# A change to a kernel

A Trainium2 kernel in Tile. Each change is traced through the code before it is run; then its result is given, and at the end why.

## The reference

~~~python
import math
import jax, jax.numpy as jnp
from jax import lax
import numpy as np
D_MODEL = 1024
BATCH = 1
SEQ = 256
DEPTH = 2
CHUNK = 64
N_META = 16
SSM_WIDTH = D_MODEL // 2
SSM_GROUP = 16
N_SSM_GROUPS = SSM_WIDTH // SSM_GROUP
SSM_STATE = 64
HEAD_DIM = 64
ATTN_HEADS = (D_MODEL // 2) // HEAD_DIM
ATTN_WIDTH = ATTN_HEADS * HEAD_DIM
Q_BLOCK = 128
D_FF = 2816
N_BRANCH = 2
RMS_EPS = 1e-6
DT_MIN, DT_MAX = 1e-3, 1e-1
IN_WIDTH = SSM_WIDTH + 3 * ATTN_WIDTH + ATTN_HEADS + N_BRANCH * D_MODEL
kernel_name = "hybrid_s5_fox_macaron_meta"
def rmsnorm(x, g):
    xf = x.astype(jnp.float32)
    y = xf * lax.rsqrt(jnp.mean(xf * xf, axis=-1, keepdims=True) + RMS_EPS)
    return (y * g.astype(jnp.float32)).astype(x.dtype)
def swiglu(h, w_gate, w_up, w_down):
    return (jax.nn.silu(h @ w_gate) * (h @ w_up)) @ w_down
def _complex_combine(left, right):
    a1r, a1i, b1r, b1i = left
    a2r, a2i, b2r, b2i = right
    return (a2r * a1r - a2i * a1i,
            a2r * a1i + a2i * a1r,
            a2r * b1r - a2i * b1i + b2r,
            a2r * b1i + a2i * b1r + b2i)
def s5_mixer(u, a_re, a_im, log_dt, b_re, b_im, c_re, c_im, d_skip, w_glu):
    f32 = jnp.float32
    bsz, L, _ = u.shape
    ug = u.astype(f32).reshape(bsz, L, N_SSM_GROUPS, SSM_GROUP)
    dt = jnp.exp(log_dt.astype(f32))[:, None]
    lam_re = a_re.astype(f32)
    lam_im = a_im.astype(f32)
    mag = jnp.exp(lam_re * dt)
    ab_re = mag * jnp.cos(lam_im * dt)
    ab_im = mag * jnp.sin(lam_im * dt)
    den = lam_re * lam_re + lam_im * lam_im
    n_re = ab_re - 1.0
    coef_re = (n_re * lam_re + ab_im * lam_im) / den
    coef_im = (ab_im * lam_re - n_re * lam_im) / den
    bu_re = jnp.einsum('blgc,gpc->blgp', ug, b_re.astype(f32))
    bu_im = jnp.einsum('blgc,gpc->blgp', ug, b_im.astype(f32))
    bb_re = coef_re * bu_re - coef_im * bu_im
    bb_im = coef_re * bu_im + coef_im * bu_re
    a_r = jnp.broadcast_to(ab_re, bb_re.shape)
    a_i = jnp.broadcast_to(ab_im, bb_im.shape)
    _, _, h_re, h_im = lax.associative_scan(_complex_combine, (a_r, a_i, bb_re, bb_im), axis=1)
    y = (jnp.einsum('blgp,gcp->blgc', h_re, c_re.astype(f32))
         - jnp.einsum('blgp,gcp->blgc', h_im, c_im.astype(f32))
         + d_skip.astype(f32).reshape(N_SSM_GROUPS, SSM_GROUP) * ug)
    y = jax.nn.gelu(y.reshape(bsz, L, SSM_WIDTH)).astype(u.dtype)
    z = y @ w_glu
    return z[..., :SSM_WIDTH] * jax.nn.sigmoid(z[..., SSM_WIDTH:])
def forgetting_attention(q, k, v, f_logit):
    L = q.shape[1]
    log_f = jax.nn.log_sigmoid(f_logit.astype(jnp.float32))
    cum = jnp.cumsum(log_f, axis=1).transpose(0, 2, 1)
    scale = HEAD_DIM ** -0.5
    outs = []
    for start in range(0, L, Q_BLOCK):
        end = min(start + Q_BLOCK, L)
        qb = q[:, start:end]
        kb = k[:, :end]
        vb = v[:, :end]
        s = jnp.einsum('bqhd,bkhd->bhqk', qb, kb).astype(jnp.float32) * scale
        s = s + cum[:, :, start:end, None] - cum[:, :, None, :end]
        causal = jnp.arange(end)[None, :] <= jnp.arange(start, end)[:, None]
        s = jnp.where(causal, s, -jnp.inf)
        p = jax.nn.softmax(s, axis=-1)
        outs.append(jnp.einsum('bhqk,bkhd->bqhd', p.astype(v.dtype), vb))
    return jnp.concatenate(outs, axis=1)
def setup_inputs(seed: int = 0) -> dict:
    key = jax.random.key(seed)
    ks = iter(jax.random.split(key, 40))
    f32 = jnp.float32
    def nrm(shape, scale):
        return jax.random.normal(next(ks), shape, f32) * scale
    def gain(shape):
        return 1.0 + nrm(shape, 0.02)
    G, P, C = N_SSM_GROUPS, SSM_STATE, SSM_GROUP
    x = jax.random.normal(next(ks), (BATCH, SEQ, D_MODEL), f32)
    meta = nrm((N_META, D_MODEL), 1.0)
    g_ffn1 = gain((DEPTH, D_MODEL))
    w1_gate = nrm((DEPTH, D_MODEL, D_FF), D_MODEL ** -0.5)
    w1_up = nrm((DEPTH, D_MODEL, D_FF), D_MODEL ** -0.5)
    w1_down = nrm((DEPTH, D_FF, D_MODEL), D_FF ** -0.5)
    g_mix = gain((DEPTH, D_MODEL))
    w_in = nrm((DEPTH, D_MODEL, IN_WIDTH), D_MODEL ** -0.5)
    b_gate = nrm((DEPTH, N_BRANCH * D_MODEL), 0.02)
    b_f = 2.0 + nrm((DEPTH, ATTN_HEADS), 0.5)
    n_idx = jnp.arange(P, dtype=f32)
    ssm_a_re = -0.5 + nrm((DEPTH, G, P), 0.01)
    ssm_a_im = math.pi * n_idx + nrm((DEPTH, G, P), 0.01)
    ssm_log_dt = jax.random.uniform(next(ks), (DEPTH, G), f32,
                                    minval=math.log(DT_MIN), maxval=math.log(DT_MAX))
    ssm_b_re = nrm((DEPTH, G, P, C), (2.0 * C) ** -0.5)
    ssm_b_im = nrm((DEPTH, G, P, C), (2.0 * C) ** -0.5)
    ssm_c_re = nrm((DEPTH, G, C, P), (2.0 * P) ** -0.5 * 4.0)
    ssm_c_im = nrm((DEPTH, G, C, P), (2.0 * P) ** -0.5 * 4.0)
    ssm_d = nrm((DEPTH, SSM_WIDTH), 1.0)
    w_glu = nrm((DEPTH, SSM_WIDTH, 2 * SSM_WIDTH), SSM_WIDTH ** -0.5)
    w_br_a = nrm((DEPTH, SSM_WIDTH, D_MODEL), SSM_WIDTH ** -0.5)
    w_br_b = nrm((DEPTH, ATTN_WIDTH, D_MODEL), ATTN_WIDTH ** -0.5)
    w_o = nrm((DEPTH, D_MODEL, D_MODEL), D_MODEL ** -0.5)
    g_ffn2 = gain((DEPTH, D_MODEL))
    w2_gate = nrm((DEPTH, D_MODEL, D_FF), D_MODEL ** -0.5)
    w2_up = nrm((DEPTH, D_MODEL, D_FF), D_MODEL ** -0.5)
    w2_down = nrm((DEPTH, D_FF, D_MODEL), D_FF ** -0.5)
    g_final = gain((D_MODEL,))
    return {"x": x, "meta": meta,
            "g_ffn1": g_ffn1, "w1_gate": w1_gate, "w1_up": w1_up, "w1_down": w1_down,
            "g_mix": g_mix, "w_in": w_in, "b_gate": b_gate, "b_f": b_f,
            "ssm_a_re": ssm_a_re, "ssm_a_im": ssm_a_im, "ssm_log_dt": ssm_log_dt,
            "ssm_b_re": ssm_b_re, "ssm_b_im": ssm_b_im, "ssm_c_re": ssm_c_re, "ssm_c_im": ssm_c_im,
            "ssm_d": ssm_d, "w_glu": w_glu, "w_br_a": w_br_a, "w_br_b": w_br_b, "w_o": w_o,
            "g_ffn2": g_ffn2, "w2_gate": w2_gate, "w2_up": w2_up, "w2_down": w2_down,
            "g_final": g_final}
def reference(x, meta, g_ffn1, w1_gate, w1_up, w1_down, g_mix, w_in, b_gate, b_f,
              ssm_a_re, ssm_a_im, ssm_log_dt, ssm_b_re, ssm_b_im, ssm_c_re, ssm_c_im,
              ssm_d, w_glu, w_br_a, w_br_b, w_o, g_ffn2, w2_gate, w2_up, w2_down, g_final):
    bsz = x.shape[0]
    h = jnp.concatenate([jnp.broadcast_to(meta[None].astype(x.dtype), (bsz, N_META, D_MODEL)), x], axis=1)
    L = h.shape[1]
    o_u = 0
    o_q = o_u + SSM_WIDTH
    o_k = o_q + ATTN_WIDTH
    o_v = o_k + ATTN_WIDTH
    o_f = o_v + ATTN_WIDTH
    o_g = o_f + ATTN_HEADS
    for l in range(DEPTH):
        h = h + 0.5 * swiglu(rmsnorm(h, g_ffn1[l]), w1_gate[l], w1_up[l], w1_down[l])
        n = rmsnorm(h, g_mix[l])
        z = n @ w_in[l]
        u = z[..., o_u:o_q]
        q = z[..., o_q:o_k].reshape(bsz, L, ATTN_HEADS, HEAD_DIM)
        k = z[..., o_k:o_v].reshape(bsz, L, ATTN_HEADS, HEAD_DIM)
        v = z[..., o_v:o_f].reshape(bsz, L, ATTN_HEADS, HEAD_DIM)
        f_logit = z[..., o_f:o_g] + b_f[l]
        gates = jax.nn.sigmoid(z[..., o_g:] + b_gate[l])
        y_a = s5_mixer(u, ssm_a_re[l], ssm_a_im[l], ssm_log_dt[l], ssm_b_re[l], ssm_b_im[l],
                       ssm_c_re[l], ssm_c_im[l], ssm_d[l], w_glu[l])
        y_b = forgetting_attention(q, k, v, f_logit).reshape(bsz, L, ATTN_WIDTH)
        merged = gates[..., :D_MODEL] * (y_a @ w_br_a[l]) + gates[..., D_MODEL:] * (y_b @ w_br_b[l])
        h = h + merged @ w_o[l]
        h = h + 0.5 * swiglu(rmsnorm(h, g_ffn2[l]), w2_gate[l], w2_up[l], w2_down[l])
    return rmsnorm(h[:, N_META:], g_final)
_drawn_inputs = setup_inputs
def setup_inputs(seed=0):
    import zlib
    import numpy as np
    out = dict(_drawn_inputs(seed))
    spreads = {}
    factors = {'g_ffn1': 4.446,
     'g_mix': 5.09,
     'b_gate': 8.0,
     'ssm_a_re': 8.0,
     'g_ffn2': 5.161,
     'g_final': 2.793}
    for name, (base, spread) in spreads.items():
        noise = np.random.default_rng([zlib.crc32(name.encode()), seed]).standard_normal(out[name].shape)
        drawn = base * np.exp(spread * noise) if base else spread * noise
        out[name] = __import__('jax').numpy.asarray(drawn.astype(out[name].dtype))
    for name, factor in factors.items():
        out[name] = (out[name] * factor).astype(out[name].dtype)
    return out
~~~

## The kernel

This version passes the check below. Parts that the changes do not touch are left out, as marked.

~~~python
import numpy as np
import concourse.bacc as bacc
import concourse.bass as bass
import concourse.tile as tile
from concourse import bass_utils, mybir
F32 = mybir.dt.float32
F32R = mybir.dt.float32r
I32 = mybir.dt.int32
AF = mybir.ActivationFunctionType
ALU = mybir.AluOpType
AX = mybir.AxisListType
PSUM = bass.MemoryType.PSUM
P = 128
D = 1024
KD = D // P
SEQ = 256
NMETA = 16
T = SEQ + NMETA
DFF = 2816
NF = DFF // P
DEPTH = 2
HEADS = 8
HD = 64
NJ = 16
TS = T // 2
EPS = 1e-6
LEAD = 4
RAW = 4
SMALL = 200
# ... lines 30 to 39 stand in the diff
MASKED = -float(2.0 ** 100)
O_U, O_Q, O_K, O_V, O_F, O_G = 0, 512, 1024, 1536, 2048, 2056
MAGIC = 12582912.0
TOKB = ((0, NMETA), (NMETA, P), (NMETA + P, P))
PCOL = {}
def _pcols():
    n = 0
    for name, w in (("g1", KD), ("gm", KD), ("g2", KD), ("bg", 16), ("bf", 1), ("d", 4)):
        for l in range(DEPTH):
            PCOL[name, l] = n
            n += w
    PCOL["gf", 0] = n
    n += KD
    for name in ("are", "aim", "ldt"):
        PCOL[name, 0] = n
# ... lines 55 to 65 stand in the diff
    blocks, where, off = [], [], 0
    for i, w in enumerate(units):
        if i > 4 and blocks and blocks[-1][1] + w <= BLOCK:
            blocks[-1][1] += w
        else:
            blocks.append([off, w])
        where.append((len(blocks) - 1, blocks[-1][1] - w, w))
        off += w
    return blocks, where, off
BLOCKS, WHERE, NCOL = plan()
class Slots:
    def __init__(self, pool, tag, n, shape):
        self.pool, self.tag, self.shape = pool, tag, shape
        self.free, self.held, self.count = list(range(n)), {}, 0
    def take(self, dt=F32):
        i = self.free.pop(0)
        self.count += 1
        t = self.pool.tile(self.shape, dt, tag=f"{self.tag}{i}", name=f"{self.tag}{i}_{self.count}", bufs=1)
        self.held[id(t)] = (i, t)
        return t
    def give(self, *tiles):
        for t in tiles:
            self.free.append(self.held.pop(id(t))[0])
# ... lines 89 to 95 left out
    def give(self):
        self.slots.give(*self.t)
class Weights:
    def __init__(self, nc, pool, dram):
        self.nc, self.pool, self.dram = nc, pool, dram
        self.raw, self.part = {}, {}
# ... lines 102 to 106 left out
        t = self.pool.tile([P, BLOCK], F32, tag="raw", name=f"raw{self.nb}", bufs=RAW)
        src = self.dram[off * P : (off + w) * P].rearrange("(p n) -> p n", p=P)
        self.nc.sync.dma_start(t[:, :w], src)
        self.raw[self.nb] = t
        self.nb += 1
    def high(self, parts=1):
# ... lines 113 to 119 left out
        hi = self.pool.tile([P, D], F32R, tag="wh", name=f"wh{i}", bufs=LEAD + 1)
# ... lines 121 to 124 left out
    def low(self, parts=1):
# ... lines 126 to 129 left out
        hi, r = self.part[i]
        lo = self.pool.tile([P, D], F32R, tag="wl", name=f"wl{i}", bufs=LEAD)
# ... lines 132 to 136 left out
    def take(self):
        hi, lo = self.part.pop(self.nu)
        self.nu += 1
        return hi, lo
def body(tc, nc, ins, out):
    v, s, pe = nc.vector, nc.scalar, nc.tensor
    with (
        tc.tile_pool(name="const", bufs=1) as cp,
        tc.tile_pool(name="w", bufs=1) as wp,
        tc.tile_pool(name="m4", bufs=1) as mp,
        tc.tile_pool(name="tmp", bufs=1) as tp,
        tc.tile_pool(name="ps", bufs=1, space=PSUM) as pp,
        tc.tile_pool(name="b2", bufs=1, space=PSUM) as bp,
        tc.manual_schedule(),
    ):
        names = iter(range(10**6))
        halves = Slots(mp, "m", 17, [P, 4, T])
        banks = Slots(pp, "ps", 6, [P, 512])
        temps = Slots(tp, "t", 6, [P, T])
        bank, tmp = banks.take, temps.take
        def big(n, dt=F32):
            return Tiles(halves, n, dt)
        def buf(tag, bufs, shape, dt=F32):
            return tp.tile(shape, dt, tag=tag, name=f"{tag}{next(names)}", bufs=bufs)
        W = Weights(nc, wp, ins["wts"])
        h = cp.tile([P, KD, T], F32, name="h")
        par = cp.tile([P, NPAR], F32, name="par")
        con = cp.tile([P, NCONST], F32, name="con")
        nc.scalar.dma_start(par, ins["par"])
        for d in range(0, KD, 2):
            nc.sync.dma_start(h[:, d : d + 2], ins["hT"][:, d : d + 2])
# ... lines 168 to 174 stand in the diff
        v.memset(eps, EPS)
        s.activation(buf("nbf", 2, [P, 1]), eps, AF.Copy, scale=eps)
        acc = cp.tile([P, T], F32, name="acc")
        rstd = cp.tile([P, T], F32, name="rstd")
        def pc(name, l, i=0, n=1):
            c = PCOL[name, l] + i
            return par[:, c : c + n]
        state = {"tick": 0, "bg": None, "credit": 0.0, "budget": FFN_BUDGET}
        queue, tails, mids = [], [], []
        tail = tails.append
        def later(n, fn):
            queue.append((state["tick"] + n, fn))
        def due(limit):
            while True:
                for i, (t, fn) in enumerate(queue):
                    if t <= limit:
                        queue.pop(i)
                        fn()
# ... lines 193 to 201 stand in the diff
                    state["bg"] = g = None
                elif c < 0:
                    return
                else:
                    state["credit"] -= c
        def tick():
            state["tick"] += 1
            pump = not state.pop("pumped", False)
            if pump:
                W.high()
# ... lines 212 to 218 stand in the diff
            due(10**9)
            while tails:
# ... lines 221 to 242 stand in the diff
                if i == 0:
                    W.high()
                    W.low()
                    state["pumped"] = True
            for ps, hi, lo, c0 in specs:
                unit(ps, hi, lo, c0, range(early, kts), xh, xl, 0, t0, False, True, l0)
        def split(hi, lo, x, then=None, when=None):
            s.copy(hi, x)
            def low():
                v.tensor_sub(lo, x, hi.bitcast(F32))
                if then is not None:
                    then()
            if when is None:
                later(1, low)
            else:
                when(low)
        def norm_in(d, gname, l, hh, hl, t0):
            x, g = h[:, d, t0:], pc(gname, l, d)
            a, b = hh(d)[:, t0:], hl(d)[:, t0:]
            s.activation(a, x, AF.Copy, scale=g)
            def low():
                v.scalar_tensor_tensor(b, x, g, a.bitcast(F32), ALU.mult, ALU.subtract)
            later(1, low)
        def square(d, t0):
            q = acc if d == 0 else tmp()
            s.activation(q[:, t0:], h[:, d, t0:], AF.Square)
            def add():
# ... lines 270 to 283 left out
        def ffn(hh, hl, t0, finish, opening=None, closing=None):
# ... lines 285 to 330 left out
                def e(ps=ps, d=d):
                    t = tmp()
                    v.tensor_mul(t[:, t0:], ps[:, :n], rstd[:, t0:])
                    banks.give(ps)
                    v.scalar_tensor_tensor(h[:, d, t0:], t[:, t0:], 0.5, h[:, d, t0:], ALU.mult, ALU.add)
                    temps.give(t)
                    finish(d)
# ... lines 338 to 542 left out
        def ssm_branch(l, uh, ul, yr, t0, ready):
            n = T - t0
            def bu(j):
                pb = bp.tile([P, 2, 512], F32, tag="b2", name=f"bu{next(names)}")
                m, q = divmod(j, 4)
                rows = slice(32 * q, 32 * q + 32)
# ... lines 549 to 584 left out
            for j in range(NJ):
# ... lines 586 to 599 left out
                mg = ssm["mag"][:, l * NJ + j : l * NJ + j + 1].to_broadcast([P, T])
                for r in range(2):
                    v.tensor_tensor_scan(g[:, r], mg, p[:, r], 0.0, ALU.mult, ALU.add)
# ... lines 603 to 605 left out
                while not halves.free:
                    yield -1
                qt.append(halves.take())
                yield from turn(qt[q], g, j)
                if q == 3:
                    def finish(m=m, qt=qt):
                        if not banks.free:
                            mids.append(finish)
                            return
                        ps = out_m(m, qt)
                        halves.give(*qt)
                        def store():
                            s.copy(yr(m)[:, t0:], ps[:, :n])
                            banks.give(ps)
                            stored.append(m)
# ... lines 621 to 636 stand in the diff
            ready = set()
            def have_u(ps, m):
                u = tmp()
                scaled(ps, u, 0)
                def done():
                    temps.give(u)
                    ready.add(m)
                split(uh(m), ul(m), u, done)
            state["bg"] = ssm_branch(l, uh, ul, yr, t0, ready)
            state["budget"] = QKV_BUDGET
            for m in range(4):
                if m == 0:
                    first = [bank(), bank()]
                    group([(p, *W.take(), 0) for p in first], KD - 1, KD, hh, hl, 0)
                    norm_scale(0)
                ps = first[m] if m < 2 else bank()
                if m >= 2:
                    unit(ps, *W.take(), 0, KD, hh, hl, 0, 0)
# ... lines 655 to 686 stand in the diff
            later(1, forget1)
            pt = bank()
            for b, (o, w) in enumerate(TOKB):
                pe.transpose(pt[:w, b * P : (b + 1) * P], rstd[:, o : o + w], ident)
            def turned(pt=pt):
                for b, (_, w) in enumerate(TOKB):
                    s.copy(rT[:w, b : b + 1], pt[:w, b * P : b * P + 1])
                banks.give(pt)
            later(1, turned)
            for m in range(4):
                ps = bank()
# ... lines 698 to 704 stand in the diff
                        pt = bank()
                        for b, (o, w) in enumerate(TOKB):
                            pe.transpose(pt[:w, b * P : (b + 1) * P], t[:, o : o + w], ident)
                        def e3():
                            for b, (o, w) in enumerate(TOKB):
                                s.activation(
                                    vn[:w, b, m * P : (m + 1) * P], pt[:w, b * P : (b + 1) * P], AF.Copy,
                                    scale=rT[:w, b : b + 1],
                                )
                            banks.give(pt)
                        later(1, e3)
                    later(1, e2)
                later(1, e1)
            for m in range(8):
                ps = bank()
                lo = 0 if m < 4 else t0
                unit(ps, *W.take(), 0, KD, hh, hl, 0, lo)
# ... lines 722 to 752 stand in the diff
                            bias=mx[:, b : b + 1], scale=0.125, accum_out=rs[:, b : b + 1],
                        )
                    banks.give(ps)
# ... lines 756 to 762 stand in the diff
                later(1, soft)
                heads[hd] = (pt, cols)
# ... lines 765 to 771 stand in the diff
                pe.transpose(pb[:, 0:P], pt[:, T + NMETA : T + NMETA + P], ident)
                pe.transpose(pb[:, P : 2 * P], pt[:, NMETA : NMETA + P], ident)
                pe.transpose(pb[:, 2 * P : 3 * P], pt[:, NMETA + P : T], ident)
# ... lines 775 to 781 stand in the diff
                later(1, e)
            def values(m):
                ps = bank()
                pair = []
                for r0 in range(2):
# ... lines 787 to 794 stand in the diff
                    pe.matmul(ps[rows, NMETA + P : T], lhsT=vn[:, 2, cc], rhs=fb[:, 2 * P :], start=False, stop=False)
                for rows, cc, fa, fb in pair:
                    pe.matmul(ps[rows, NMETA:T], lhsT=vn[:, 1, cc], rhs=fb[:, : 2 * P], start=False, stop=True)
                def e():
                    split(yb(m)[:, t0:], yb(4 + m)[:, t0:], ps[:, t0:T], lambda: banks.give(ps), tail)
                later(1, e)
            def gelus():
                for m in stored:
                    y = yr(m)[:, t0:]
# ... lines 804 to 809 stand in the diff
                state["budget"] = GATE_BUDGET if i < 11 else LATE_BUDGET
                if i == 8:
                    qs.give()
                    ks.give()
                    gA = big(8)
                g, m = (gB, i) if i < 8 else (gA, i - 8)
                ps = bank()
                unit(ps, *W.take(), 0, KD, hh, hl, 0, t0)
                tick()
                def e(ps=ps, dst=g(m)[:, t0:], late=i >= 16 - LATE_GATES):
                    if late:
                        s.copy(dst, ps[:, :n])
                    else:
                        v.tensor_mul(dst, ps[:, :n], rstd[:, t0:])
                    banks.give(ps)
                later(1, e)
                if 5 <= i < 12 and i % 2 == 1:
                    values((i - 5) // 2)
                if 3 <= i < 11:
# ... lines 829 to 834 stand in the diff
            gate_todo = [(gB, 8, m) for m in range(8)] + [(gA, 0, m) for m in range(8)]
            def gates(k):
                for g, o, m in gate_todo[:k]:
                    if o == 0 and m >= 8 - LATE_GATES:
                        v.tensor_mul(g(m)[:, t0:], g(m)[:, t0:], rstd[:, t0:])
                    s.activation(g(m)[:, t0:], g(m)[:, t0:], AF.Sigmoid, bias=pc("bg", l, o + m))
                del gate_todo[:k]
            def branch_b(i):
                hi, lo = W.take()
                for k in range(2):
                    ps = bank()
                    unit(ps, hi, lo, k * 512, 4, yb, yb, 0, t0, l0=4)
                    def e(ps=ps, d=2 * i + k):
                        v.tensor_mul(gB(d)[:, t0:], ps[:, :n], gB(d)[:, t0:])
                        banks.give(ps)
                    later(2, e)
                gates(1)
                tick()
# ... lines 853 to 857 left out
            state["budget"] = FFN_BUDGET
# ... lines 859 to 864 left out
            for m in range(4):
                if m == 0:
                    specs = []
                    for _ in range(2):
                        hi, lo = W.take()
                        specs += [(bank(), hi, lo, 0), (bank(), hi, lo, 512)]
                    group(specs, 3, 4, ya, ya, t0, 4)
                elif m > 1:
                    hi, lo = W.take()
# ... lines 874 to 877 left out
                def e(p1=p1, p2=p2, m=m):
                    t = tmp()
                    s.activation(t[:, :n], p2[:, :n], AF.Sigmoid)
                    def e2():
                        v.tensor_mul(t[:, :n], t[:, :n], p1[:, :n])
                        banks.give(p1, p2)
                        split(zg(m)[:, t0:], zg(4 + m)[:, t0:], t[:, :n], lambda: temps.give(t))
                    later(1, e2)
# ... lines 886 to 890 left out
            mh, ml = big(8, F32R), big(8, F32R)
            for i in range(4):
                if i + EARLY_B < 4:
                    branch_b(i + EARLY_B)
                hi, lo = W.take()
# ... lines 896 to 902 left out
                    def e(ps=specs[k][0], d=2 * i + k):
                        t = tmp()
                        v.tensor_mul(t[:, :n], ps[:, :n], gA(d)[:, t0:])
                        banks.give(ps)
                        v.tensor_add(t[:, :n], t[:, :n], gB(d)[:, t0:])
                        split(mh(d)[:, t0:], ml(d)[:, t0:], t[:, :n], lambda: temps.give(t))
# ... lines 909 to 916 left out
            first = [bank(), bank()]
            group([(p, *W.take(), 0) for p in first], 6, KD, mh, ml, t0)
            for d in range(8):
# ... lines 920 to 922 left out
                def e(ps=ps, d=d):
                    v.tensor_add(h[:, d, t0:], ps[:, :n], h[:, d, t0:])
                    banks.give(ps)
                    finish(d)
                tick()
                later(1, e)
            mh.give()
            ml.give()
            flush()
        warm = bank()
        for i in range(WARM):
            pe.matmul(warm[:, :P], lhsT=ones, rhs=ones, start=i == 0, stop=i == WARM - 1)
        banks.give(warm)
        hh, hl = big(KD, F32R), big(KD, F32R)
        for d in range(KD):
            norm_in(d, "g1", 0, hh, hl, 0)
            state["tick"] += 1
            due(state["tick"])
            if d == 1:
                W.high(2)
                W.low(2)
            elif d == 5:
                W.high(2)
                W.low(2)
        flush()
        W.high()
# ... lines 949 to 962 stand in the diff
            yield from ssm_tables(0)
        def squares():
            for d in range(KD):
                later(d // 3, lambda d=d: square(d, 0))
            due(state["tick"])
            later(START, constants)
            later(START, lambda: state.update(bg=setup_then_tables()))
        rows, ms, rms = [], [], buf("rms", 1, [P, 4])
        def prepare():
            both = bp.tile([P, 2, 512], F32, tag="b2", name="rows0")
            rows.append((both[:, 0], both[:, 1]))
            rows.append((bank(), bank()))
            s.activation(rms[:, 2:3], eps, AF.Sqrt)
        def final(d):
            t0 = NMETA
            x, q, g = tmp(), acc if d == 0 else tmp(), pc("gf", 0, d)
            s.activation(q[:, t0:], h[:, d, t0:], AF.Square)
            if d < KD - 1:
                s.activation(x[:, t0:], h[:, d, t0:], AF.Copy, scale=g)
            else:
                v.tensor_scalar(x[:, t0:], h[:, d, t0:], g, None, ALU.mult)
            def turn():
                if 0 < d < KD - 1:
                    v.tensor_add(acc[:, t0:], acc[:, t0:], q[:, t0:])
                if d == KD - 2:
                    ms.extend((bank(), bank()))
# ... lines 989 to 1002 left out
        for l in range(DEPTH):
            last = l == DEPTH - 1
# ... lines 1005 to 1015 left out
            hh, hl = nh
            nh = []
            mixer(l, hh, hl, t0, fin("g2", l, t0))
            hh, hl = nh
            nh = []
            if not last:
                state["bg"] = ssm_tables(l + 1)
                ffn(hh, hl, t0, fin("g1", l + 1, 0))
                hh, hl = nh
# ... lines 1025 to 1030 left out
        for b in range(2):
            v.tensor_scalar(o[0][:, b], rows[b][0], rms[:, b : b + 1], None, ALU.mult)
            s.activation(o[1][:, b], rows[b][1], AF.Copy, scale=rms[:, b : b + 1])
            nc.sync.dma_start(out[b * P : (b + 1) * P, :512], o[0][:, b])
        nc.scalar.dma_start(out[:, 512:].rearrange("(b p) c -> p b c", b=2), o[1])
def _tiles(w):
    k, c = w.shape
    return w.reshape(k // P, P, c // P, P).transpose(2, 1, 0, 3)
def _stream(inp):
    out = np.empty(NCOL * P, np.float32)
    units = []
    def put(a):
        units.append(np.ascontiguousarray(a).reshape(P, -1))
    def ffn(wg, wu, wd):
        g, u, d = _tiles(wg), _tiles(wu), _tiles(wd)
        for f in range(NF):
            put(g[f])
            put(u[f])
        for i in range(KD):
            for a, b in ((0, 8), (8, 16), (16, 22)):
                put(d[i][:, a:b])
    def pair(w, c):
        t = _tiles(w)
        for a, b in c:
            put(np.concatenate([t[a], t[b]], axis=1))
    for l in range(DEPTH):
        ffn(inp["w1_gate"][l], inp["w1_up"][l], inp["w1_down"][l])
# ... lines 1058 to 1064 stand in the diff
        for i in range(EARLY_B):
            pair(inp["w_br_b"][l], [(2 * i, 2 * i + 1)])
        pair(inp["w_glu"][l], [(4 + i, i) for i in range(4)])
        for i in range(4):
            if i + EARLY_B < 4:
                pair(inp["w_br_b"][l], [(2 * (i + EARLY_B), 2 * (i + EARLY_B) + 1)])
            pair(inp["w_br_a"][l], [(2 * i, 2 * i + 1)])
        for a in _tiles(inp["w_o"][l]):
            put(a)
        ffn(inp["w2_gate"][l], inp["w2_up"][l], inp["w2_down"][l])
    assert [u.shape[1] for u in units] == layer_units() * DEPTH
    i = 0
    for off, w in BLOCKS:
        c, blk = 0, out[off * P : (off + w) * P].reshape(P, w)
# ... lines 1079 to 1083 left out
def _params(inp):
    par = np.zeros((P, NPAR), np.float32)
    def put(name, l, a):
        par[:, PCOL[name, l] : PCOL[name, l] + a.shape[1]] = a
    for l in range(DEPTH):
        for name, key in (("g1", "g_ffn1"), ("gm", "g_mix"), ("g2", "g_ffn2"), ("bg", "b_gate"), ("d", "ssm_d")):
            put(name, l, inp[key][l].reshape(-1, P).T)
        put("bf", l, np.tile(inp["b_f"][l], P // HEADS)[:, None])
    put("gf", 0, inp["g_final"].reshape(-1, P).T)
    put("are", 0, inp["ssm_a_re"].reshape(DEPTH * NJ, P).T)
    put("aim", 0, inp["ssm_a_im"].reshape(DEPTH * NJ, P).T)
    put("ldt", 0, np.repeat(inp["ssm_log_dt"][:, :, None], 64, axis=2).reshape(DEPTH * NJ, P).T)
# ... lines 1096 to 1109 stand in the diff
    C = np.zeros((DEPTH, P, 2, NJ, 32), np.float32)
    for r, (kb, kc) in enumerate((("ssm_b_re", "ssm_c_re"), ("ssm_b_im", "ssm_c_im"))):
        for gi in range(2):
            b = inp[kb].reshape(DEPTH, 4, 4, 2, 64, 16)[:, :, :, gi]
            for q in range(4):
                rows = slice(q * 32 + gi * 16, q * 32 + gi * 16 + 16)
                B[:, rows, r, :, gi * 64 : gi * 64 + 64] = b[:, :, q].transpose(0, 3, 1, 2)
            c = inp[kc].reshape(DEPTH, NJ, 2, 16, 64)[:, :, gi]
            C[:, gi * 64 : gi * 64 + 64, r, :, gi * 16 : gi * 16 + 16] = c.transpose(0, 3, 1, 2)
    return B, C
def kernel(**inputs):
    inp = {k: np.asarray(a) for k, a in inputs.items()}
    B, C = _ssm_mats(inp)
    con, conr = _consts()
    arrays = {
        "hT": np.ascontiguousarray(np.concatenate([inp["meta"], inp["x"][0]]).reshape(T, KD, P).transpose(2, 1, 0)),
        "wts": _stream(inp),
        "par": _params(inp),
        "con": con,
        "conr": conr,
# ... lines 1130 to 1133 left out
    ins = {
# ... lines 1135 to 1145 left out
~~~

## The check

Each version is built for the chip and then run in the instruction-level simulator with its race detector on. The run must end, and the outputs must be finite and agree with the reference within bounds. A version can fail by a data race, a semaphore race, a deadlock, NaN or inf, wrong values, a read of memory that it has not written, or a refusal by the build. The simulator fills memory that was never written with NaN and refuses most reads of bytes that still belong to an earlier tile. Tile gives a tile its slot at its first write; tiles of one tag take their slots in the order in which the code first writes them, while other ready work may be reordered; a deadlock over slots is found when the kernel is built.

## Change 1, to the kernel above

~~~diff
--- before.py
+++ after.py
@@ -30,10 +30,11 @@
 FFN_BUDGET = 900.0
 QKV_BUDGET = 1600.0
 GATE_BUDGET = 3000.0
-LATE_BUDGET = 2200.0
+LATE_BUDGET = 2600.0
 EARLY_B = 0
-LATE_GATES = 8
-MID = 6
+LATE_GATES = 16
+MID = 4
+SHARE = 0.5
 WARM = 10
 START = 8
 BLOCK = 1024
@@ -55,11 +56,12 @@
         n += DEPTH * NJ
     return n
 NPAR = _pcols()
-C_ID, C_LO, C_HI, C_MASK, C_SELP, C_SELM = 0, 128, 129, 0, 128, 136
-NCONST, NCONSTR = 130, 144
+C_L, C_R, C_SEL = 0, 3, 6
+R_ID, R_MASK, R_MASK0 = 0, P, 2 * P
+NCONST, NCONSTR = 14, 2 * P + NMETA
 def layer_units():
     ffn = [KD * P] * (2 * NF) + [8 * P, 8 * P, 6 * P] * KD
-    mix = [KD * P] * 33 + [KD * P] * (4 + 4 + 4 + 8)
+    mix = [KD * P] * 4 + [KD * 32] + [KD * P] * 28 + [KD * P] * (4 + 4 + 4 + 8)
     return ffn + mix + ffn
 def plan():
     units = layer_units() * DEPTH
@@ -168,7 +170,8 @@
             if d in (0, 4):
                 W.load()
         nc.gpsimd.dma_start(con, ins["con"])
-        ident = con[:, C_ID : C_ID + P]
+        rcon = cp.tile([P, NCONSTR], F32R, name="rcon")
+        identr, ident = rcon[:, R_ID : R_ID + P], rcon[:, R_ID : R_ID + P].bitcast(F32)
         ones = cp.tile([P, P], F32, name="ones")
         v.memset(ones, 1.0)
         eps = cp.tile([P, 1], F32, name="eps")
@@ -193,9 +196,9 @@
                         break
                 else:
                     return
-        def background(all_of_it=False):
+        def background(share, all_of_it=False):
             g = state["bg"]
-            state["credit"] = min(state["credit"], 0.0) + state["budget"]
+            state["credit"] = min(state["credit"], 0.0) + share * state["budget"]
             while g is not None and (all_of_it or state["credit"] > 0):
                 c = next(g, None)
                 if c is None:
@@ -212,7 +215,7 @@
             due(state["tick"])
             if pump:
                 W.low()
-            background()
+            background(1.0 - SHARE)
             while tails:
                 tails.pop(0)()
         def flush():
@@ -221,22 +224,24 @@
                 tails.pop(0)()
         def finish_background():
             while state["bg"] is not None or mids:
-                background(True)
+                background(1.0, True)
                 for fn in [mids.pop(0) for _ in range(len(mids))]:
                     fn()
                 due(state["tick"] + 1)
-        def unit(ps, hi, lo, c0, ks, xh, xl, k0, t0, first=True, last=True, l0=0):
+        def unit(ps, hi, lo, c0, ks, xh, xl, k0, t0, first=True, last=True, l0=0, width=P):
             n = T - t0
             ks = range(ks) if isinstance(ks, int) else ks
             for i in ks:
                 if len(mids) and i == MID:
                     for fn in [mids.pop(0) for _ in range(len(mids))]:
                         fn()
-                a, b = hi[:, c0 + i * P : c0 + (i + 1) * P], lo[:, c0 + i * P : c0 + (i + 1) * P]
+                if i == MID and SHARE:
+                    background(SHARE)
+                a, b = (w[:, c0 + i * width : c0 + (i + 1) * width] for w in (hi, lo))
                 mh, ml = xh(k0 + i)[:, t0:], xl(l0 + k0 + i)[:, t0:]
-                pe.matmul(ps[:, :n], lhsT=a, rhs=mh, start=first and i == ks[0], stop=False)
-                pe.matmul(ps[:, :n], lhsT=a, rhs=ml, start=False, stop=False)
-                pe.matmul(ps[:, :n], lhsT=b, rhs=mh, start=False, stop=last and i == ks[-1])
+                pe.matmul(ps[:width, :n], lhsT=a, rhs=mh, start=first and i == ks[0], stop=False)
+                pe.matmul(ps[:width, :n], lhsT=a, rhs=ml, start=False, stop=False)
+                pe.matmul(ps[:width, :n], lhsT=b, rhs=mh, start=False, stop=last and i == ks[-1])
         def group(specs, early, kts, xh, xl, t0, l0=0):
             for i, (ps, hi, lo, c0) in enumerate(specs):
                 unit(ps, hi, lo, c0, early, xh, xl, 0, t0, True, False, l0)
@@ -621,16 +626,13 @@
                         later(1, store)
                     mids.append(finish)
         stored = []
-        selp = cp.tile([P, 8], F32R, name="selp")
-        selm = cp.tile([P, 8], F32R, name="selm")
-        identr = cp.tile([P, P], F32R, name="identr")
-        maskr = cp.tile([P, P], F32R, name="maskr")
+        met = cp.tile([P, NMETA], F32, name="met")
+        fmet = cp.tile([P, P], F32, name="fmet")
         def mixer(l, hh, hl, t0, finish):
             n = T - t0
-            blocks = [b for b in range(3) if TOKB[b][0] >= t0]
             uh, ul, yr, qs, ks = big(4, F32R), big(4, F32R), big(4), big(4), big(4)
             vn = buf("vn", 1, [P, 3 * 512]).rearrange("p (b c) -> p b c", b=3)
-            cum = buf("cum", 1, [P, T], F32R)
+            cum_l, cum_r = buf("cl", 1, [P, T], F32R), buf("cr", 1, [P, T], F32R)
             def scaled(ps, dst, lo):
                 v.tensor_mul(dst[:, lo:], ps[:, : T - lo], rstd[:, lo:])
                 banks.give(ps)
@@ -655,32 +657,38 @@
                 tick()
                 later(1 if m else 2, lambda ps=ps, m=m: have_u(ps, m))
             psf = bank()
-            unit(psf, *W.take(), 0, KD, hh, hl, 0, 0)
+            unit(psf, *W.take(), 0, KD, hh, hl, 0, 0, width=32)
             tick()
             rT = buf("rT", 2, [P, 4])
             nbf = buf("nbf", 2, [P, 1])
             def forget1():
-                y, e, w, c = tmp(), tmp(), tmp(), tmp()
+                held = [tmp() for _ in range(4)]
+                y, e, w, c = (x[:32] for x in held)
                 v.tensor_scalar(nbf, pc("bf", l), -1.0, None, ALU.mult)
-                v.tensor_mul(y, psf[:, :T], rstd)
+                v.tensor_mul(y, psf[:32, :T], rstd[:32])
                 banks.give(psf)
-                s.activation(e, y, AF.Abs, bias=pc("bf", l))
+                s.activation(e, y, AF.Abs, bias=pc("bf", l)[:32])
                 s.activation(e, e, AF.Exp, scale=-1.0)
-                s.activation(y, y, AF.Relu, bias=nbf, scale=-1.0)
-                s.activation(w, e, AF.Identity, bias=ones[:, 0:1])
+                s.activation(y, y, AF.Relu, bias=nbf[:32], scale=-1.0)
+                s.activation(w, e, AF.Identity, bias=ones[:32, 0:1])
                 s.activation(c, w, AF.Ln)
                 def forget2():
                     v.scalar_tensor_tensor(w, w, -1.0, e, ALU.add, ALU.subtract)
                     v.scalar_tensor_tensor(y, y, -1.0, c, ALU.mult, ALU.subtract)
                     v.tensor_add(y, y, w)
-                    v.tensor_tensor_scan(c, ones[:, 0:1].to_broadcast([P, T]), y, 0.0, ALU.mult, ALU.add)
+                    v.tensor_tensor_scan(c, ones[:32, 0:1].to_broadcast([32, T]), y, 0.0, ALU.mult, ALU.add)
                     def forget3():
                         hi = tmp(F32R)
-                        s.copy(hi, c)
-                        s.activation(w, hi.bitcast(F32), AF.Copy, scale=con[:, C_HI : C_HI + 1])
+                        s.copy(hi[:32], c)
+                        for z, k in ((w, C_L), (e, C_R)):
+                            s.activation(
+                                z, hi[:32].bitcast(F32), AF.Identity,
+                                scale=con[:32, k : k + 1], bias=con[:32, k + 1 : k + 2],
+                            )
                         def forget4():
-                            v.scalar_tensor_tensor(cum, c, con[:, C_LO : C_LO + 1], w, ALU.mult, ALU.add)
-                            temps.give(y, e, w, c, hi)
+                            for dst, z, k in ((cum_l, w, C_L), (cum_r, e, C_R)):
+                                v.scalar_tensor_tensor(dst[:32], c, con[:32, k + 2 : k + 3], z, ALU.mult, ALU.add)
+                            temps.give(*held, hi)
                         later(2, forget4)
                     later(2, forget3)
                 later(3, forget2)
@@ -698,7 +706,7 @@
                 unit(ps, *W.take(), 0, KD, hh, hl, 0, 0)
                 tick()
                 def e1(ps=ps, m=m):
-                    t = buf("P", 3, [P, 2 * T - P + NMETA])[:, :T]
+                    t = buf("P", 3, [P, 2 * T - P])[:, :T]
                     s.copy(t, ps[:, :T])
                     banks.give(ps)
                     def e2():
@@ -722,31 +730,78 @@
                 tick()
                 dst = ks(m) if m < 4 else qs(m - 4)
                 later(1, lambda ps=ps, dst=dst, lo=lo: scaled(ps, dst, lo))
-            heads = {}
+            heads, biases = {}, {}
+            def scores_met():
+                z = tmp()
+                zz = z[:, :P].rearrange("p (m q) -> p m q", m=4)
+                v.memset(z[:, :P], 0.0)
+                for r0 in range(2):
+                    rows = slice(r0 * HD, r0 * HD + HD)
+                    v.tensor_copy(zz[rows, :, r0 * NMETA : (r0 + 1) * NMETA], qs(0, 4)[rows, :, :NMETA])
+                x = tmp(F32R)
+                v.tensor_tensor(
+                    x[:32, :P].rearrange("p (h q) -> p h q", h=HEADS),
+                    cum_l[:32, :NMETA].bitcast(F32).unsqueeze(1).to_broadcast([32, HEADS, NMETA]),
+                    con[:32, C_SEL : C_SEL + HEADS].unsqueeze(2).to_broadcast([32, HEADS, NMETA]), ALU.mult,
+                )
+                def products():
+                    ps = bank()
+                    pe.matmul(ps[:, :NMETA], lhsT=x[:32, :P], rhs=cum_r[:32, :NMETA], start=True, stop=False)
+                    pe.matmul(ps[:, :NMETA], lhsT=identr, rhs=rcon[:, R_MASK0 : R_MASK0 + NMETA], start=False, stop=False)
+                    for m in range(4):
+                        pe.matmul(
+                            ps[32 * m : 32 * m + 32, :NMETA], lhsT=zz[:, m], rhs=ks(m)[:, :NMETA], start=False, stop=True
+                        )
+                    temps.give(x, z)
+                    def soft():
+                        mx, rs = buf("mx", 2, [P, 4]), buf("rs", 2, [P, 4])
+                        v.reduce_max(mx[:, :1], ps[:, :NMETA], axis=AX.X)
+                        v.tensor_scalar(mx[:, :1], mx[:, :1], -0.125, None, ALU.mult)
+                        s.activation(met, ps[:, :NMETA], AF.Exp, bias=mx[:, :1], scale=0.125, accum_out=rs[:, :1])
+                        banks.give(ps)
+                        def soft2():
+                            v.reciprocal(rs[:, 1:2], rs[:, :1])
+                            s.activation(met, met, AF.Copy, scale=rs[:, 1:2])
+                            def flip():
+                                pa = bank()
+                                pe.transpose(pa[:NMETA, :P], met, ident)
+                                def e():
+                                    s.copy(fmet[:NMETA], pa[:NMETA, :P])
+                                    banks.give(pa)
+                                later(1, e)
+                            mids.append(flip)
+                        later(1, soft2)
+                    later(1, soft)
+                mids.append(products)
+            def bias(hd):
+                b = tmp(F32R)
+                s.activation(b[:32], cum_r[:32].bitcast(F32), AF.Copy, scale=con[:32, C_SEL + hd : C_SEL + hd + 1])
+                biases[hd] = b
             def scores(hd):
                 m, r0 = divmod(hd, 2)
                 rows = slice(r0 * HD, r0 * HD + HD)
                 ps = bank()
-                pt = buf("P", 3, [P, 2 * T - P + NMETA])
-                cols = {0: (2 * T - P, NMETA), 1: (T, NMETA + P), 2: (0, T)}
-                for b in blocks:
+                pt = buf("P", 3, [P, 2 * T - P])
+                cols = {1: (T, NMETA + P), 2: (0, T)}
+                sel = biases.pop(hd)
+                for b in (1, 2):
                     o, w = TOKB[b]
                     c, nk = cols[b]
                     qc = slice(o, o + P)
                     dst = ps[:, c : c + nk]
                     pe.matmul(dst, lhsT=qs(m)[rows, qc], rhs=ks(m)[rows, :nk], start=True, stop=False)
                     dd = ps[:, c + o : c + nk]
-                    pe.matmul(dst, lhsT=cum[:, qc], rhs=selp[:, hd : hd + 1].to_broadcast([P, nk]), start=False, stop=False)
-                    pe.matmul(dd, lhsT=identr, rhs=maskr[:, : nk - o], start=False, stop=False)
-                    pe.matmul(dst, lhsT=selm[:, hd : hd + 1].to_broadcast([P, P]), rhs=cum[:, :nk], start=False, stop=True)
+                    pe.matmul(dd, lhsT=identr, rhs=rcon[:, R_MASK : R_MASK + P], start=False, stop=False)
+                    pe.matmul(dst, lhsT=cum_l[:32, qc], rhs=sel[:32, :nk], start=False, stop=True)
+                temps.give(sel)
                 def soft():
                     mx, rs = buf("mx", 2, [P, 4]), buf("rs", 2, [P, 4])
-                    for b in blocks:
+                    for b in (1, 2):
                         c, nk = cols[b]
                         v.reduce_max(mx[:, b : b + 1], ps[:, c : c + nk], axis=AX.X)
-                    some = slice(blocks[0], 3)
+                    some = slice(1, 3)
                     v.tensor_scalar(mx[:, some], mx[:, some], -0.125, None, ALU.mult)
-                    for b in blocks:
+                    for b in (1, 2):
                         c, nk = cols[b]
                         s.activation(
                             pt[:, c : c + nk], ps[:, c : c + nk], AF.Exp,
@@ -756,7 +811,7 @@
                     def soft2():
                         rc = buf("rc", 2, [P, 4])
                         v.reciprocal(rc[:, some], rs[:, some])
-                        for b in blocks:
+                        for b in (1, 2):
                             c, nk = cols[b]
                             s.activation(pt[:, c : c + nk], pt[:, c : c + nk], AF.Copy, scale=rc[:, b : b + 1])
                     later(1, soft2)
@@ -765,7 +820,7 @@
             def flip(hd):
                 pt, cols = heads[hd]
                 pa, pb = bank(), bank()
-                for b in blocks:
+                for b in (1, 2):
                     o, w = TOKB[b]
                     c = cols[b][0]
                     pe.transpose(pa[:NMETA, o : o + w], pt[:w, c : c + NMETA], ident[:w, :w])
@@ -775,7 +830,7 @@
                 def e():
                     fa = buf("fa", 2, [P, T])
                     fb = buf("fb", 2, [P, 3 * P])
-                    s.copy(fa[:NMETA, t0:], pa[:NMETA, t0:T])
+                    s.copy(fa[:NMETA, NMETA:], pa[:NMETA, NMETA:T])
                     s.copy(fb, pb[:, : 3 * P])
                     banks.give(pa, pb)
                     heads[hd] = (fa, fb)
@@ -787,8 +842,10 @@
                     hd = 2 * m + r0
                     pair.append((slice(r0 * HD, r0 * HD + HD), slice(hd * HD, hd * HD + HD), *heads.pop(hd)))
                 if t0 == 0:
-                    for rows, cc, fa, fb in pair:
-                        pe.matmul(ps[rows, :NMETA], lhsT=vn[:NMETA, 0, cc], rhs=fa[:NMETA, :NMETA], start=True, stop=True)
+                    for r0 in range(2):
+                        rows, cc = pair[r0][:2]
+                        q = fmet[:NMETA, (2 * m + r0) * NMETA : (2 * m + r0 + 1) * NMETA]
+                        pe.matmul(ps[rows, :NMETA], lhsT=vn[:NMETA, 0, cc], rhs=q, start=True, stop=True)
                 for rows, cc, fa, fb in pair:
                     pe.matmul(ps[rows, NMETA:T], lhsT=vn[:NMETA, 0, cc], rhs=fa[:NMETA, NMETA:], start=True, stop=False)
                 for rows, cc, fa, fb in pair:
@@ -804,6 +861,7 @@
                     s.activation(y, y, AF.Gelu_apprx_tanh)
                     split(ya(m)[:, t0:], ya(4 + m)[:, t0:], y)
                 stored.clear()
+            bias(0)
             yb = big(8, F32R)
             gB, gA = big(8), None
             for i in range(16):
@@ -829,6 +887,10 @@
                     flip(i - 3)
                 if i < 8:
                     scores(i)
+                    if i == 0 and t0 == 0:
+                        scores_met()
+                if i < 7:
+                    bias(i + 1)
             hh.give()
             hl.give()
             flush()
@@ -949,14 +1011,12 @@
         W.high()
         W.low()
         def constants():
-            s.copy(identr, ident)
-            conr = tmp()
-            nc.gpsimd.dma_start(conr[:, :NCONSTR], ins["conr"])
+            slot = halves.take()
+            raw = slot.rearrange("p a t -> p (a t)")[:, :NCONSTR]
+            nc.gpsimd.dma_start(raw, ins["conr"])
             def rounded():
-                s.copy(maskr, conr[:, C_MASK : C_MASK + P])
-                s.copy(selp, conr[:, C_SELP : C_SELP + 8])
-                s.copy(selm, conr[:, C_SELM : C_SELM + 8])
-                temps.give(conr)
+                s.copy(rcon, raw)
+                halves.give(slot)
             later(2, rounded)
         def setup_then_tables():
             yield from ssm_setup()
@@ -1058,7 +1118,7 @@
         w = inp["w_in"][l]
         for a in _tiles(w[:, O_U : O_U + 512]):
             put(a)
-        put(_tiles(np.tile(w[:, O_F : O_F + HEADS], (1, P // HEADS)))[0])
+        put(np.tile(w[:, O_F : O_F + HEADS], (1, 32 // HEADS)).reshape(KD, P, 32).transpose(1, 0, 2))
         for o in (O_V, O_K, O_Q, O_G + D, O_G + D + 512, O_G, O_G + 512):
             for a in _tiles(w[:, o : o + 512]):
                 put(a)
@@ -1096,14 +1156,19 @@
     return par
 def _consts():
     c, r = np.zeros((P, NCONST), np.float32), np.zeros((P, NCONSTR), np.float32)
-    c[:, C_ID : C_ID + P] = np.eye(P)
-    r[:, C_MASK : C_MASK + P] = np.where(np.arange(P)[None, :] <= np.arange(P)[:, None], 0.0, MASKED)
+    i = np.arange(P)
+    r[:, R_ID : R_ID + P] = np.eye(P)
+    r[:, R_MASK : R_MASK + P] = np.where(i[None, :] <= i[:, None], 0.0, MASKED)
+    r[:, R_MASK0 : R_MASK0 + NMETA] = np.where(i[None, :NMETA] <= i[:, None] % NMETA, 0.0, MASKED)
+    for k, o in ((C_L, 0), (C_R, 2 * HEADS)):
+        c[: 4 * HEADS, k + 1] = 1.0
+        c[o : o + 2 * HEADS, k + 1] = 0.0
+        c[o : o + HEADS, k] = 1.0
+        c[o + HEADS : o + 2 * HEADS, k] = -1.0
+        c[o + HEADS : o + 2 * HEADS, k + 2] = 1.0
     for hd in range(HEADS):
-        r[[hd, HEADS + hd], C_SELP + hd] = 8.0
-        r[[hd, HEADS + hd], C_SELM + hd] = -8.0
-    c[HEADS : 2 * HEADS, C_LO] = 1.0
-    c[:HEADS, C_HI] = 1.0
-    c[HEADS : 2 * HEADS, C_HI] = -1.0
+        c[[hd, HEADS + hd], C_SEL + hd] = 8.0
+        c[[2 * HEADS + hd, 3 * HEADS + hd], C_SEL + hd] = -8.0
     return c, r
 def _ssm_mats(inp):
     B = np.zeros((DEPTH, P, 2, 4, P), np.float32)
~~~

### Trace

1. The diff, hunk by hunk.
- Constants: `LATE_BUDGET`, `LATE_GATES = 16`, `MID = 4`, `SHARE = 0.5`.
- `con` shrinks to 14 columns and `conr` grows to 272; the fifth mixer unit is 256 wide.
- `ident` and `identr` become views of the new F32R tile `rcon`.
- `background` takes a share and is also pumped inside `unit` at `i == MID`; `unit` gains `width`.
- `selp`, `selm`, `identr`, `maskr` tiles go; `met`, `fmet`, `cum_l`, `cum_r` come.
- The forget chain runs on partitions 0 to 31.
- Tag `P` shrinks from 432 to 416 columns.
- New `scores_met` (temps `z`, `x`, two banks) and `bias` (one temp).
- `scores`, `soft`, `flip` cover blocks 1 and 2 only; `values` reads `fmet`.
- `constants` stages `conr` in a `halves` slot.
- Host: `_stream` and `_consts`.

2. `LATE_GATES`. Does any gate get `rstd` twice or never? `late=i >= 16 - LATE_GATES` becomes `i >= 0`, true for all 16 gates, so every gate is stored by `s.copy(dst, ps[:, :n])` without `rstd`. The later scaling reads `if o == 0 and m >= 8 - LATE_GATES`. `gate_todo` holds `(gB, 8, m)` and `(gA, 0, m)`. With the old value 8, late meant i = 8 to 15, which is exactly `gA`, and the condition rescaled all of `gA`. With 16, i = 0 to 7 (`gB`) is also copied raw, but `o == 8` fails the condition. The diff has no hunk in `gates` or in the `e` of the gate loop. `gB` therefore enters `AF.Sigmoid` without the factor `rstd`.

3. Size of that error. `norm_in` writes `h * g` into `hh`, `hl` with no `rstd`, so `ps` holds the un-normalised product. The reference uses `rmsnorm(h, g_mix)`. With `g_ffn1` scaled by 4.446, the FFN1 gate and up values have a spread near 4.4, their product near 10 or more, so `h` has an rms of several units before the mixer. The logits of `gB` come out several times too large. The sigmoid stays finite, and `branch_b` multiplies the wrong gate into the output. This is a certain numerical fault on every schedule.

4. `nbf[:32]`. It is written on all partitions by `v.tensor_scalar(nbf, pc("bf", l), ...)` before use. `y`, `e`, `w`, `c` are slices, and `temps.give(*held, hi)` returns the original tiles by id, so `Slots.give` finds them.

5. Weight unit. The host array has shape (1024, 32), reshaped to (8, 128, 32) and transposed to (128, 8, 32), 256 columns, equal to `KD * 32`. `unit` slices `i * 32` to `(i + 1) * 32`. In `plan`, the preceding block is 1024 full, so 256 opens a block, and 256 + 1024 > 1024 closes it. Column j of the unit is head j mod 8, matching `np.tile(b_f, 16)`. The widths used in `high` and `low` are in lines left out.

6. Bias algebra. For `C_L` (o = 0): rows 0 to 7 give hi, rows 8 to 15 give c − hi, rows 16 to 31 give 1. For `C_R` (o = 16): rows 0 to 15 give 1, rows 16 to 23 hi, rows 24 to 31 c − hi. `sel` is `cum_r` times +8 on rows hd and 8+hd, and −8 on rows 16+hd and 24+hd. The product `cum_l.T @ sel` is 8·cum[q] − 8·cum[k], and the scale 0.125 restores cum[q] − cum[k]. Columns: `C_L` 0 to 2, `C_R` 3 to 5, `C_SEL` 6 to 13, total 14, which agrees with `NCONST`.

7. `scores` in PSUM. Block 1 uses columns 272 to 416, block 2 columns 0 to 272; `dd` is 128 wide in both (288 to 416, 144 to 272). Block 1 finishes before block 2's `start=True` clears the bits, and the data stays. The last matmul has K = 32 on row tile 0, while for odd heads the first matmul sits on rows 64 to 127. The Trainium skill, page "PSUM — Partial Sum Buffer", warns that different row tiles must not write one bank at once. The full-array `identr` matmul stands between the two within a block. At the boundary from block 1 to block 2, the K = 32 matmul at rows 0 to 31 is directly followed by the rows 64 to 127 matmul into the same bank for odd heads. The skill's measured collision is for row tiles of one tiling mode, and these are of size 32 and 64; a conflict remains possible, not shown.

8. `scores_met`. The first matmul writes all 128 partitions with `start=True`. Output partition h·16+q gets 8·cum_h[q] − 8·cum_h[k] from `x` (rows 16+ carry 1 · −8). The mask uses `i % NMETA`. For m, `zz[:, m]` holds head 2m in columns 0 to 15 on rows 0 to 63 and head 2m+1 in columns 16 to 31 on rows 64 to 127, zeros elsewhere by the memset, landing on partitions 32m onward. m = 3 starts at partition 96, which the Trainium skill, page "TensorE: Matmul & The Clock Gate", lists among the allowed positions, though it says float32r matmuls force a full column group only for that dtype; these four are F32. `qs(0, 4)` depends on `Tiles`, whose lines are left out.

9. `fmet` timing. `scores_met` is called at i = 0; `products` runs at MID of unit 1, `soft` at tick 1 or 2, `soft2` one later, `flip` at MID of unit 3 at the latest 4, the copy one tick later. `values(0)` is called after the tick of i = 5, so the write is traced first. With `t0 != 0` neither the write nor the read is issued.

10. `cum_r` before `bias(0)`. `forget1` to `forget4` take 1 + 3 + 2 + 2 = 8 ticks; the v and k/q loops give 12 ticks before `bias(0)`. `rcon` is written 2 ticks after `constants` at START = 8; the mixer is far later, and uses of `ident` in `ssm_tables` are in lines left out.

11. Pools. `bias` holds one temp, and `scores_met` two more for half a unit, out of 6; the background's use is not printed, so an empty `free` list cannot be counted. `pa[:NMETA, NMETA:T]` is written by blocks 1 and 2, columns 16 to 272, exactly what is copied. `rcon` at 1088 B replaces 1088 B of removed tiles and `con` shrinks, so space growth is about 1 KiB from `cum_r` plus `met`, `fmet`.

12. Weighing. The missing `rstd` on `gB` (steps 2, 3) follows from printed lines on every schedule and yields finite wrong values. A row-tile bank conflict (step 7) or a refusal by the build over slots or operands would come earlier, but each is only possible. The forecast is wrong values.

Verdict before the run: it gives wrong values (chance of passing: 6 in 100).

### Result

The version gave wrong values.

~~~text
output 0 (1, 256, 1024): relative error 2.077e-01 (under 2e-2 is asked for); farthest at (0, 205, 107): 4.52677583694458 for 0.9740568995475769
~~~

## Trying a fix

Steps 2 and 3 found this fault: the relative error of 2.077e-01, farthest at (0, 205, 107), fits finite `gB` logits without `rstd`. A repair must apply `rstd` once to every late gate. Testing the gate's emission index in `gates` keeps `LATE_GATES = 16`.

~~~diff
--- before.py
+++ after.py
@@ -898,5 +898,5 @@
             def gates(k):
                 for g, o, m in gate_todo[:k]:
-                    if o == 0 and m >= 8 - LATE_GATES:
+                    if 8 - o + m >= 16 - LATE_GATES:
                         v.tensor_mul(g(m)[:, t0:], g(m)[:, t0:], rstd[:, t0:])
                     s.activation(g(m)[:, t0:], g(m)[:, t0:], AF.Sigmoid, bias=pc("bg", l, o + m))
~~~

`gB(m)` is emitted at i = m and `gA(m)` at i = 8 + m, so `8 - o + m` equals that index for o = 8 and o = 0. Both tests now agree, and each of the 16 gates is scaled once. The patch adds eight in-place multiplies per mixer and no tile or bank. The order of `gate_todo` is kept. The run reached its comparison, so the remaining risk is a second numerical fault hidden under the first, against which the bias and mask algebra checks out. Chance of passing: 91 in 100.

The patched version passed the check.

The pass confirms the cause: the comparison now holds, and no second numerical fault large enough to fail it lay under the first. It was not run on a chip. The patch cures the fault, because `8 - o + m` is the index i that the store tests, for both `gB` and `gA`. It gives up no part of the change: `LATE_GATES = 16`, `MID = 4` and `SHARE = 0.5` stay. No other printed place had to change for the check to pass.

## Why change 1 failed

The rule comes from the code: `norm_in` leaves `rstd` out of `hh` and `hl`, so each gate product must be multiplied by `rstd` exactly once before `AF.Sigmoid`, either at the store or in `gates`. With `LATE_GATES = 8` the late stores were exactly the eight `gA` tiles, the ones that `o == 0` lets through, and that agreement protected these lines. A chip would also compute wrong values, since the multiplication is absent from the program.

The trace in hindsight. Step 2 decided it, with step 3 showing that `ps` lacks `rstd`; the sizes in step 3 are estimates, not run. One remark in step 8 is false: that float32r matmuls force the full column group is stated in the Trainium skill's page "PSUM — Partial Sum Buffer", not on the page that step 8 names, and it is stated there for fp8 DoubleRow matmuls as well, so not for that dtype only. The remark did not bear on the result.

Step 7's possible bank conflict between row tiles: neither run reported a race, and the patched version has the same `scores` matmuls; the chip's behaviour there was not run. The results also settle that the build accepted the operands and that `temps` did not run empty (step 11). Steps 5 (`high`, `low`), 8 (`qs(0, 4)`), 10 (`ssm_tables`) and 11 (background temps) rested on left-out lines and said so.

To carry over. When a constant that defers a scaling is changed, find both the condition that skips the scaling and the condition that applies it later, and list by index that they select the same tiles at the new value.
